# A change to a kernel

A Trainium2 kernel in raw Bass. Each change is traced through the code before it is run; then its result is given, and at the end why.

## The inputs

From the reference program:

~~~python
D_MODEL = 1024
BATCH = 1
SEQ = 256
DEPTH = 1
CHUNK = 64
N_META = 16
META_PAD = CHUNK - N_META
D_MIX = D_MODEL
GLA_HEADS = 4
GLA_VAL = D_MIX // 2
GLA_DV = GLA_VAL // GLA_HEADS
GLA_KEY = GLA_VAL // 2
GLA_DK = GLA_KEY // GLA_HEADS
GLA_GATE_RANK = 16
GLA_TAU = 16.0
SSD_INNER = D_MIX - GLA_VAL
SSD_HEADDIM = 64
SSD_HEADS = SSD_INNER // SSD_HEADDIM
SSD_GROUPS = 2
SSD_HEADS_PER_GROUP = SSD_HEADS // SSD_GROUPS
SSD_STATE = 128
SSD_CONV = 4
SSD_CONV_CH = SSD_INNER + 2 * SSD_GROUPS * SSD_STATE
IN_SPLITS = (GLA_KEY, GLA_KEY, GLA_VAL, GLA_VAL, GLA_GATE_RANK, SSD_INNER, SSD_CONV_CH, SSD_HEADS)
D_IN_PROJ = sum(IN_SPLITS)
N_EXPERTS = 32
TOP_K = 4
D_FF = D_MODEL
SWIGLU_LIMIT = 7.0
SWIGLU_ALPHA = 1.702
MOE_BLOCK = 256
DEEPNORM_ALPHA = (2.0 * DEPTH) ** 0.25
DEEPNORM_BETA = (8.0 * DEPTH) ** -0.25
LN_EPS = 1e-5
RMS_EPS = 1e-6
kernel_name = "hymba_gla_ssd_deepnorm_moe"
~~~

The reference program's inputs, by name, type and shape:

~~~text
x: float32 [1, 256, 1024]
meta_tokens: float32 [16, 1024]
ln_in_g: float32 [1024]
ln_in_b: float32 [1024]
w_in: float32 [1, 1024, 3096]
gla_w_a2: float32 [1, 16, 256]
gla_b_a: float32 [1, 256]
gla_norm_g: float32 [1, 512]
ssd_conv_w: float32 [1, 4, 1024]
ssd_conv_b: float32 [1, 1024]
ssd_dt_bias: float32 [1, 8]
ssd_a_log: float32 [1, 8]
ssd_d: float32 [1, 8]
ssd_norm_g: float32 [1, 512]
w_out: float32 [1, 1024, 1024]
ln1_g: float32 [1, 1024]
ln1_b: float32 [1, 1024]
router_w: float32 [1, 1024, 32]
router_b: float32 [1, 32]
moe_w_gate: float32 [1, 32, 1024, 1024]
moe_w_up: float32 [1, 32, 1024, 1024]
moe_b_gate: float32 [1, 32, 1024]
moe_b_up: float32 [1, 32, 1024]
moe_w_down: float32 [1, 32, 1024, 1024]
moe_b_down: float32 [1, 32, 1024]
ln2_g: float32 [1, 1024]
ln2_b: float32 [1, 1024]
~~~

## The kernel

This version passes the check below. Parts that the changes do not touch are left out, as marked.

~~~python
import concourse.bass as bass
from concourse import mybir
from contextlib import ExitStack
F32 = mybir.dt.float32
BF16 = mybir.dt.bfloat16
I32 = mybir.dt.int32
U32 = mybir.dt.uint32
ALU = mybir.AluOpType
ACT = mybir.ActivationFunctionType
AX_X = mybir.AxisListType.X
P = 128
D = 1024
KT = D // P
SEQ = 256
NT = SEQ // P
META = 16
TOK = META + SEQ
CHUNK = 64
NCH = SEQ // CHUNK
GKEY, GVAL, GH, GDK, GDV, GRANK = 256, 512, 4, 64, 128, 16
TAU = 16.0
SIN, SHD, SHEADS, SGRP, SST, NCONV = 512, 64, 8, 2, 128, 4
XBC = SIN + 2 * SGRP * SST
XC = XBC // P
NE, FF = 32, 1024
LIMIT, SALPHA = 7.0, 1.702
DN_ALPHA = 2.0 ** 0.25
LN_EPS, RMS_EPS = 1e-5, 1e-6
# ... lines 29 to 31 left out
UW = 2048
UPE = 3 * D * FF // (P * UW)
UNROLL = 4
SL = 64
NJ = SEQ // SL
MAXX = NT * P * 4 // SL
W_ORDER = [C_XBC + 256 * i for i in range(4)] + [C_K, C_V, C_V + 256, C_Q, C_Z, C_Z + 256, C_OG, C_OG + 256]
U_XBC, U_K, U_V, U_Q, U_Z, U_OG, U_OUT = 0, 4, 5, 7, 8, 10, 12
def build(nc, x, meta, ln_in_g, ln_in_b, w_in, gla_w_a2, gla_b_a, gla_norm_g, ssd_conv_w, ssd_conv_b,
          ssd_dt_bias, ssd_a_log, ssd_d, ssd_norm_g, w_out, ln1_g, ln1_b, router_w, router_b,
          w_gate, w_up, b_gate, b_up, w_down, b_down, ln2_g, ln2_b, out):
    with ExitStack() as ctx:
        def sb(name, shape, dt=F32):
            return ctx.enter_context(nc.sbuf_tensor(name, shape, dt))
        def sem(name):
            return ctx.enter_context(nc.semaphore(name))
        ring = sb("ring", [P, RING, UW])
        arena = sb("arena", [P, 19392])
        bank = [ctx.enter_context(nc.psum_tensor(f"bank{i}", [P, 512], F32)) for i in range(8)]
        def cut(at, *shape, parts=P, dt=F32):
            n = 1
            for s in shape:
                n *= s
            words = n if dt in (F32, I32, U32) else n // 2
            v = arena[0:parts, at:at + words]
            if dt is not F32:
                v = v.bitcast(dt)
            if len(shape) == 2:
                v = v.rearrange("p (a b) -> p a b", a=shape[0])
            if len(shape) == 3:
                v = v.rearrange("p (a b c) -> p a b c", a=shape[0], b=shape[1])
            return v
        xh = cut(0, NT, D)
# ... lines 65 to 71 left out
        lnbc = cut(5248, 2, D)
        normg = cut(7296, D)
        v_t = cut(8320, NT, GVAL)
        og = cut(8320, NT, GVAL)
# ... lines 76 to 81 stand in the diff
        cacc = cut(11648, 2, TOK)
        csig = cut(12192, 2, TOK)
        CT = cut(12736, SGRP, SEQ)
        xs = cut(13248, 3, SIN)
        y1 = cut(14784, NT, SIN)
        Bt = cut(15808, 3, SGRP * SST)
        Sg = cut(16576, NCH + 1, 2, GDV)
        prow = cut(16576, P, parts=72)
        w_a2e = cut(16704, GKEY, parts=25)
# ... lines 91 to 93 left out
        b_dn = cut(11648, D, parts=NE)
# ... lines 95 to 97 left out
        bparts = cut(13248, 2, FF, parts=96, dt=BF16)
        braw = cut(16576, 2, FF, parts=96)
# ... lines 100 to 104 left out
        y_s = cut(14784, 512)
        GT = cut(15296, SEQ, parts=NE)
        selG = cut(7296, 2, NT, P)
        sel = cut(7808, 2, NT, SL)
        selGT = cut(15808, SEQ)
# ... lines 110 to 112 left out
        z2 = cut(11648, NT, D)
# ... lines 114 to 128 left out
        flag_e = cut(9344, 3, NE, parts=1)
# ... lines 130 to 136 stand in the diff
            for s in shape:
                n *= s
            v = small[:, o[0]:o[0] + n]
            o[0] += n
            if len(shape) == 2:
                v = v.rearrange("p (a b) -> p a b", a=shape[0])
            return v
        stats = sm(2, 6)
        mv = sm(3, 2)
        rstd = sm(3)
        vtmp = sm(3)
        pcol = sm(72)
        dtb = sm(SHEADS)
        alog = sm(SHEADS)
        dskip = sm(SHEADS)
# ... lines 152 to 154 left out
        dt_c = sm(3, SHEADS)
        dt_w = sm(3, SHEADS)
# ... lines 157 to 165 stand in the diff
        ident = sb("ident", [P, P])
        tri = sb("tri", [P, P])
        ones = sb("ones", [P, P])
        x_in = [sem(f"x_in{t}") for t in range(NT)]
        meta_in, params_in, small_in, lnin_in, normg_in = sem("meta_in"), sem("params_in"), sem("small_in"), sem("lnin_in"), sem("normg_in")
        ln1_in, ln2_in, bias_in, late_in, out_done = sem("ln1_in"), sem("ln2_in"), sem("bias_in"), sem("late_in"), sem("out_done")
# ... lines 172 to 174 left out
        consts, zeroed, pads = sem("consts"), sem("zeroed"), sem("pads")
        pe_step, dve_step, act_step, pool_step, xstep = sem("pe_step"), sem("dve_step"), sem("act_step"), sem("pool_step"), sem("xstep")
        var_in, rstd_in, xhat = sem("var_in"), sem("rstd_in"), sem("xhat")
        pcol_ps, pcol_ok, hT_ps, hT_act, hT_dve, h_ok = sem("pcol_ps"), sem("pcol_ok"), sem("hT_ps"), sem("hT_act"), sem("hT_dve"), sem("h_ok")
        conv_ps, conv, csig_ok, silu, cT_ps, cT_ok = sem("conv_ps"), sem("conv"), sem("csig_ok"), sem("silu"), sem("cT_ps"), sem("cT_ok")
        sT_ps, sT_ok, dtT_ps, dtx_ok, dt_e, dt_ok = sem("sT_ps"), sem("sT_ok"), sem("dtT_ps"), sem("dtx_ok"), sem("dt_e"), sem("dt_ok")
        dsum_ps, dsum_ok, wx_ok, y1_ok = sem("dsum_ps"), sem("dsum_ok"), sem("wx_ok"), sem("y1_ok")
# ... lines 182 to 198 stand in the diff
                n[0] += 1
# ... lines 200 to 212 stand in the diff
        def slot(s):
            return ring[:, s, :].rearrange("p (k n) -> p k n", k=2)
        block = ctx.enter_context(nc.Block())
        @block.sync
# ... lines 217 to 228 stand in the diff
            w_used = [(conv_ps, 2), (conv_ps, 4), (conv_ps, 6), (conv_ps, 8), (k_ps, 1), (half_used, 1), (v_ps, 3), (q_ps, 1),
                      (half_used, 2), (z_ps, 2), (half_used, 3), (og_ps, 2), (wout_ps, 3), (wout_ps, 3), (wout_ps, 4), (wout_ps, 4)]
# ... lines 231 to 247 left out
            nx = sp.value_load(xcount[0:1, 0:1], min_val=0, max_val=MAXX)
            with sp.If(nx > 0):
                sp.wait_ge(list_ok, 2)
                with sp.Fori(0, nx) as i:
                    sp.wait_ge(d_ps, i + NE)
# ... lines 253 to 258 stand in the diff
            link(nc.gpsimd.memset(ident[:, :], 0.0))
            nc.gpsimd.affine_select(out=ident[:, :], in_=ident[:, :], compare_op=ALU.not_equal, fill=1.0,
                                    base=0, pattern=[[-1, P]], channel_multiplier=1).then_inc(consts, 1)
            nc.gpsimd.memset(ones[:, :], 1.0).then_inc(consts, 1)
            link(nc.gpsimd.memset(tri[:, :], 1.0 / TAU))
# ... lines 264 to 275 stand in the diff
                    dst, at = cacc[:, c % 2, :], slice(0, TOK)
                else:
                    dst, at = CT[:, c - 6, :], slice(META, TOK)
                nc.gpsimd.tensor_tensor(dst, cacc[:, c % 2, at], csig[:, c % 2, at], ALU.mult).then_inc(silu, 1)
            pool.wait_ge(cT_ok, 4)
            for t in range(NT):
                ins = nc.gpsimd.tensor_tensor(y1[:, t, :].rearrange("p (h q) -> p h q", h=SHEADS),
# ... lines 283 to 292 stand in the diff
                           channel_multiplier=0, allow_small_or_imprecise_dtypes=True).then_inc(iota_ok, 1)
# ... lines 294 to 297 left out
                                             channel_multiplier=1))
# ... lines 299 to 342 stand in the diff
                nc.scalar.activation(dst, dst, ACT.Exp, scale=-0.5).then_inc(done, 1)
            def mixT_evac(b, kt):
                nc.scalar.activation(mixT[:, kt:kt + 2, :].rearrange("p a n -> p (a n)"), b[:, :], ACT.Copy).then_inc(mixT_act, 1)
# ... lines 346 to 377 left out
            link(nc.scalar.activation(tmpf, tmpf, ACT.Exp, scale=-1.0))
# ... lines 379 to 387 stand in the diff
            nc.scalar.activation(flat(decs), bank[6][:, 32:64], ACT.Exp).then_inc(dsum_ok, 1)
            act.wait_ge(D_ps, 1)
# ... lines 390 to 395 stand in the diff
            act.wait_ge(q_ps, 1)
            nc.scalar.activation(qT[:, :, :].rearrange("p a n -> p (a n)"), bank[5][:, :], ACT.Copy, scale=GDK ** -0.5).then_inc(q_ok, 1)
            for t in range(NT):
                act.wait_ge(z_ps, t + 1)
# ... lines 400 to 435 stand in the diff
            act.dma_start(b_dn[:, :], b_down[0]).then_inc(late_in, 16)
# ... lines 437 to 442 stand in the diff
                inv_sqrt(vtmp[:, t:t + 1], rstd[:, t:t + 1], var1, t + 1, rstd1)
            for t in range(NT):
# ... lines 445 to 448 left out
                ins.then_inc(h1T_act, 1)
            act.wait_ge(top_ok, 1)
# ... lines 451 to 456 stand in the diff
            def xT_evac(n, par):
                act.wait_ge(gath_ps, n + 1)
                if not isinstance(n, int) or n >= 2:
# ... lines 460 to 471 stand in the diff
                nc.scalar.activation(hidT[:, :, :].rearrange("p c n -> p (c n)"), bank[7][:, :], ACT.Copy).then_inc(hidT_ok, 1)
# ... lines 473 to 478 left out
            act.wait_ge(list_ok, 1)
            nx = act.value_load(xcount[0:1, 0:1], min_val=0, max_val=MAXX)
            with act.If(nx > 0):
                with act.Fori(0, nx) as i:
                    xT_evac(i + (NE + 1), 0)
# ... lines 484 to 493 stand in the diff
            mm = nc.tensor.matmul
            tr = nc.tensor.transpose
# ... lines 496 to 644 left out
            def ssd_out(c):
                pe.wait_ge(Ss_ok, c + 1)
                r = CHUNK * ((c - 1) % 2)
                b = bank[(4, 1)[(c - 1) // 2]]
                for g in range(SGRP):
                    ins = mm(b[r:r + CHUNK, g * 256:(g + 1) * 256], CT[:, g, (c - 1) * CHUNK:c * CHUNK], Ss[:, c % 3, g * 256:(g + 1) * 256],
                             start=True, stop=True)
# ... lines 652 to 664 stand in the diff
                                 start=kt == 0, stop=kt == KT - 1)
                    if hf:
# ... lines 667 to 691 stand in the diff
                    for kt in kts:
                        ins = mm(b[:, :], mixT[:, kt, t * P:(t + 1) * P],
# ... lines 694 to 709 left out
            for t in range(NT):
                pe.wait_ge(h1_hat, t + 1)
                for half in range(2):
                    b = bank[((0, 5), (6, 7))[t][half]]
                    for j in range(4):
# ... lines 715 to 724 stand in the diff
            pe.wait_ge(mask_ok, 1)
            pe.wait_ge(iota_ok, 2)
# ... lines 727 to 730 left out
            mm(bank[5][0:1, 2 * NE:3 * NE], ones[:, 0:1], mask[:, 1, :], start=False, stop=True).then_inc(pos_ps, 1)
            pe.wait_ge(mask_ok, 2)
# ... lines 733 to 759 stand in the diff
                        mm(b[h * SL:(h + 1) * SL, :], oh[:, par, :], bparts[:, m, h * 512:(h + 1) * 512], start=True, stop=False)
                    for q in range(4):
                        arrived(4 * m + q)
                        for k in range(2):
                            kt = 2 * q + k
                            for h in range(2):
# ... lines 766 to 778 stand in the diff
                    ins = tr(bank[7][:, c * P:(c + 1) * P], u_c[:, c * P:(c + 1) * P], ident[:, :])
                ins.then_inc(hidT_ps, 1)
                pe.wait_ge(selGT_ok, n + 1)
                pe.wait_ge(hidT_ok, n + 1)
# ... lines 783 to 800 left out
            pe.wait_ge(bparts_ok, 1)
# ... lines 802 to 808 stand in the diff
                with pe.Fori(0, nx) as i:
# ... lines 810 to 816 stand in the diff
            ts = nc.vector.tensor_scalar
            tt = nc.vector.tensor_tensor
            stt = nc.vector.scalar_tensor_tensor
            copy = nc.vector.tensor_copy
            for b in (4, 5, 6):
                nc.vector.memset(bank[b][:, 0:NCONV - 1], 0.0).then_inc(pads, 1)
            link(nc.vector.memset(sT[:, :], 1.0))
# ... lines 824 to 834 stand in the diff
                link(last)
# ... lines 836 to 922 left out
            for t in range(NT):
                dve.wait_ge(z_sig, t + 1)
                tt(z_t[:, t, :], z_t[:, t, :], bank[(0, 5)[t]][:, :], ALU.mult).then_inc(z_ok, 1)
            for t in range(NT):
                dve.wait_ge(y_ps, 2 * t + 2)
# ... lines 928 to 938 stand in the diff
                    at = slice(g * 256, (g + 1) * 256)
                    ins = stt(z_t[:, t, at], y1[:, t, at], rry[:, 2 * t + g:2 * t + g + 1], normg[:, GVAL + g * 256:GVAL + (g + 1) * 256],
# ... lines 941 to 962 stand in the diff
                    dve.wait_ge(wout_ps, 2 * t + nb + 1)
# ... lines 964 to 1010 left out
            def select(n, e, par, j=0):
# ... lines 1012 to 1021 left out
                ts(oh[:, par, :], ones[0:96, 0:SL], eid[0:96, at], None, ALU.mult).then_inc(sel_ok, 1)
# ... lines 1023 to 1025 left out
            link(ins)
# ... lines 1027 to 1034 stand in the diff
                dve.wait_ge(g_ps, n + 1)
                ts(a_c, bank[4][:, :], LIMIT, None, ALU.min).then_inc(a_ok, 1)
                dve.wait_ge(u_ps, n + 1)
# ... lines 1038 to 1041 left out
                tt(a_c, a_c, s_c, ALU.mult).then_inc(as_ok, 1)
                dve.wait_ge(u_ok, n + 1)
                dve.wait_ge(as_ok, n + 1)
# ... lines 1045 to 1051 stand in the diff
            with dve.Fori(1, NE // UNROLL) as it:
                for k in range(UNROLL):
# ... lines 1054 to 1060 stand in the diff
                    ins.then_inc(xstep, 1)
# ... lines 1062 to 1065 left out
                for i in range(MAXX):
                    for src, dst in ((flag_e, xlf[:, 0, :]), (flag_j, xlf[:, 1, :])):
                        lx(stt(xscr, rank, float(i + 1), src[:, :, :].rearrange("p j e -> p (j e)"), ALU.is_equal, ALU.mult,
                               accum_out=dst[:, i:i + 1]))
                copy(xlist2[:, :, :], xlf[:, :, :]).then_inc(list_ok, 1)
                dve.wait_ge(list_ok, 2)
                with dve.Fori(0, nx) as i:
                    e = dve.value_load(xlist[0:1, bass.ds(i, 1)], min_val=0, max_val=NE - 1)
# ... lines 1074 to 1094 stand in the diff
def kernel(**inputs):
# ... lines 1096 to 1107 left out
~~~

## The check

Each version is built for the chip and then run in the instruction-level simulator with its race detector on. The run must end, and the outputs must be finite and agree with the reference within bounds. A version can fail by a data race, a semaphore race, a deadlock, NaN or inf, wrong values, a read of memory that it has not written, or a refusal by the build. The simulator fills memory that was never written with NaN and refuses most reads of bytes that still belong to an earlier tile.

## Change 1, to the kernel above

~~~diff
--- before.py
+++ after.py
@@ -76,6 +76,7 @@
         k_t = cut(9344, NT, GKEY)
         tmp = cut(9856, NT, GKEY)
         z_t = cut(9344, NT, SIN)
+        o_n = cut(10368, NT, GVAL)
         la = cut(10368, NT, GKEY)
         expD = cut(10880, GKEY)
         qT = cut(11136, 2, SEQ)
@@ -130,7 +131,7 @@
         flag_j = cut(9440, 3, NE, parts=1)
         xlf = cut(9536, 2, MAXX, parts=1)
         xscr = cut(9568, 3 * NE, parts=1)
-        small = sb("small", [P, 332])
+        small = sb("small", [P, 336])
         o = [0]
         def sm(*shape):
             n = 1
@@ -157,9 +158,8 @@
         decs = sm(NCH, SHEADS)
         decg = sm(8)
         ssy, sso = sm(4), sm(8)
-        rmy, rmo = sm(4), sm(8)
-        rry, rro = sm(4), sm(8)
-        rmt = sm(8)
+        rm, rr, rmt = sm(12), sm(12), sm(12)
+        rry, rro = rr[:, 0:4], rr[:, 4:12]
         vnew = sm(3)
         gmax = sm(NT)
         gsum = sm(NT)
@@ -182,17 +182,18 @@
         la_ps, la_sp, la_ok, D_ps, D_ok, kdec = sem("la_ps"), sem("la_sp"), sem("la_ok"), sem("D_ps"), sem("D_ok"), sem("kdec")
         k_ps, v_ps, v_ok, q_ps, q_ok = sem("k_ps"), sem("v_ps"), sem("v_ok"), sem("q_ps"), sem("q_ok")
         us_ps, Ss_ok, ug_ps, Sg_ok, y_ps, o_ps = sem("us_ps"), sem("Ss_ok"), sem("ug_ps"), sem("Sg_ok"), sem("y_ps"), sem("o_ps")
-        z_ps, z_sig, z_ok, og_ps, og_sig, og_ok, og_g = sem("z_ps"), sem("z_sig"), sem("z_ok"), sem("og_ps"), sem("og_sig"), sem("og_ok"), sem("og_g")
-        rms_in, y_mid, ssq_y, rms_y, mix_y, ssq_o, rms_o, mix_o = sem("rms_in"), sem("y_mid"), sem("ssq_y"), sem("rms_y"), sem("mix_y"), sem("ssq_o"), sem("rms_o"), sem("mix_o")
+        z_ps, z_sig, z_ok, og_ps, og_sig = sem("z_ps"), sem("z_sig"), sem("z_ok"), sem("og_ps"), sem("og_sig")
+        y_mid, ssq, rms_in, rms, mix_y, o_ok, mix_o = sem("y_mid"), sem("ssq"), sem("rms_in"), sem("rms"), sem("mix_y"), sem("o_ok"), sem("mix_o")
         mixT_ps, mixT_act, mixT_dve, wout_ps = sem("mixT_ps"), sem("mixT_act"), sem("mixT_dve"), sem("wout_ps")
         var1, rstd1, h1_hat, h1_ok, h1T_ps, h1T_act, h1T_dve, logit_ps = (sem("var1"), sem("rstd1"), sem("h1_hat"), sem("h1_ok"), sem("h1T_ps"),
                                                                           sem("h1T_act"), sem("h1T_dve"), sem("logit_ps"))
-        top_ok, gexp, mask_ok, pos_ps, pos_ok, GT_ps, GT_ok, acc0 = sem("top_ok"), sem("gexp"), sem("mask_ok"), sem("pos_ps"), sem("pos_ok"), sem("GT_ps"), sem("GT_ok"), sem("acc0")
-        iota_ok, bparts_ok, extra_ok, list_ok = sem("iota_ok"), sem("bparts_ok"), sem("extra_ok"), sem("list_ok")
+        top_ok, gexp, mask_ok, pos_ps, GT_ps, GT_ok = sem("top_ok"), sem("gexp"), sem("mask_ok"), sem("pos_ps"), sem("GT_ps"), sem("GT_ok")
+        iota_ok, bparts_ok, list_ok = sem("iota_ok"), sem("bparts_ok"), sem("list_ok")
         sel_ok, gath_ps, xT_ok, selT_ps, selGT_ok = sem("sel_ok"), sem("gath_ps"), sem("xT_ok"), sem("selT_ps"), sem("selGT_ok")
         g_ps, u_ps, a_ok, sig_ok, u_ok, as_ok, hid_ok = sem("g_ps"), sem("u_ps"), sem("a_ok"), sem("sig_ok"), sem("u_ok"), sem("as_ok"), sem("hid_ok")
-        hidT_ps, hidT_ok, d_ps, yd_ok, scat = sem("hidT_ps"), sem("hidT_ok"), sem("d_ps"), sem("yd_ok"), sem("scat")
-        z2_ok, rstd2, fin = sem("z2_ok"), sem("rstd2"), sem("fin")
+        hidT_ps, hidT_ok, d_ps, yd_ok = sem("hidT_ps"), sem("hidT_ok"), sem("d_ps"), sem("yd_ok")
+        scat = [sem(f"scat{t}") for t in range(NT)]
+        z2_ok, rstd2, rstd_ok, scaled, fin0, fin1 = sem("z2_ok"), sem("rstd2"), sem("rstd_ok"), sem("scaled"), sem("fin0"), sem("fin1")
         def linker(eng, s):
             n = [0]
             def link(ins):
@@ -200,13 +201,8 @@
                 ins.then_inc(s, 1)
                 eng.wait_ge(s, n[0])
             return link
-        def row(v):
-            return v[0, :].rearrange("(a n) -> a n", a=1)
-        def spread(v, n):
-            return v.broadcast_to([n, v.shape[1]]) if v.shape[0] == 1 else v
-        units = {0: w_gate, 1: w_up, 2: w_down}
         def unit_src(e, u):
-            m = units[u // (UPE // 3)]
+            m = (w_gate, w_up, w_down)[u // (UPE // 3)]
             q = u % (UPE // 3)
             return m[0, e].rearrange("(k p) n -> p k n", p=P)[:, 2 * q:2 * q + 2, :] if isinstance(e, int) else \
                 m[0, bass.ds(e, 1)].rearrange("a (k p) n -> p (a k) n", p=P)[:, 2 * q:2 * q + 2, :]
@@ -217,12 +213,28 @@
         def _(sp):
             for t in range(NT):
                 sp.dma_start(xh[:, t, :], x[0, t * P:(t + 1) * P, :]).then_inc(x_in[t], 16)
+            sp.dma_start(prow[0:8, :], ln_in_g.rearrange("(c p) -> c p", p=P)).then_inc(params_in, 16)
+            sp.dma_start(prow[8:16, :], ln_in_b.rearrange("(c p) -> c p", p=P)).then_inc(params_in, 16)
+            sp.dma_start(prow[16:48, :], ssd_conv_w[0].rearrange("j (c p) -> (j c) p", p=P)).then_inc(params_in, 16)
+            sp.dma_start(prow[48:56, :], ssd_conv_b[0].rearrange("(c p) -> c p", p=P)).then_inc(params_in, 16)
+            sp.dma_start(prow[56:64, :], ln1_g[0].rearrange("(c p) -> c p", p=P)).then_inc(params_in, 16)
+            sp.dma_start(prow[64:72, :], ln1_b[0].rearrange("(c p) -> c p", p=P)).then_inc(params_in, 16)
             for n, c0 in enumerate(W_ORDER):
                 sp.dma_start(ring[:, n, :].rearrange("p (k n) -> p k n", k=KT),
                              w_in[0, :, c0:c0 + 256].rearrange("(k p) n -> p k n", p=P)).then_inc(landed[n], 16)
                 if n == 3:
                     sp.dma_start(w_small[:, :, 0:GRANK], w_in[0, :, C_A1:C_A1 + GRANK].rearrange("(k p) n -> p k n", p=P)).then_inc(small_in, 16)
                     sp.dma_start(w_small[:, :, GRANK:24], w_in[0, :, C_DT:C_DT + SHEADS].rearrange("(k p) n -> p k n", p=P)).then_inc(small_in, 16)
+                    sp.wait_ge(zeroed, 1)
+                    sp.dma_start(w_a2e[0:GRANK, :], gla_w_a2[0]).then_inc(small_in, 16)
+                    sp.dma_start(w_a2e[24:25, :], gla_b_a).then_inc(small_in, 16)
+                    sp.dma_start(dtb, ssd_dt_bias.broadcast_to([P, SHEADS])).then_inc(small_in, 16)
+                    sp.dma_start(alog, ssd_a_log.broadcast_to([P, SHEADS])).then_inc(small_in, 16)
+                    sp.dma_start(dskip, ssd_d.broadcast_to([P, SHEADS])).then_inc(small_in, 16)
+            sp.dma_start(lnbc[:, 0, :], ln_in_g.rearrange("(a n) -> a n", a=1).broadcast_to([P, D])).then_inc(lnin_in, 16)
+            sp.dma_start(lnbc[:, 1, :], ln_in_b.rearrange("(a n) -> a n", a=1).broadcast_to([P, D])).then_inc(lnin_in, 16)
+            sp.dma_start(normg[:, 0:GVAL], gla_norm_g.broadcast_to([P, GVAL])).then_inc(normg_in, 16)
+            sp.dma_start(normg[:, GVAL:D], ssd_norm_g.broadcast_to([P, SIN])).then_inc(normg_in, 16)
             for n in range(4):
                 sp.dma_start(ring[:, U_OUT + n, :].rearrange("p (k n) -> p k n", k=KT),
                              w_out[0, :, 256 * n:256 * n + 256].rearrange("(k p) n -> p k n", p=P)).then_inc(landed[U_OUT + n], 16)
@@ -253,6 +265,8 @@
                     e = sp.value_load(xlist[0:1, bass.ds(i, 1)], min_val=0, max_val=NE - 1)
                     for u in range(UPE):
                         sp.dma_start(slot(u), unit_src(e, u)).then_inc(landed[u], 16)
+            sp.wait_ge(fin0, 1)
+            sp.dma_start(out[0, 0:P, :], z2[:, 0, :]).then_inc(out_done, 16)
         @block.gpsimd
         def _(pool):
             link = linker(pool, pool_step)
@@ -264,12 +278,6 @@
             link(nc.gpsimd.affine_select(out=tri[:, :], in_=tri[:, :], compare_op=ALU.is_gt, fill=0.0,
                                          base=0, pattern=[[-1, P]], channel_multiplier=1))
             nc.gpsimd.memset(tri[CHUNK:P, 0:CHUNK], 0.0).then_inc(consts, 1)
-            pool.wait_ge(lnin_in, 32)
-            pool.wait_ge(hT_ps, KT)
-            for t in range(NT):
-                link(nc.gpsimd.tensor_tensor(xh[:, t, :], xh[:, t, :], lnbc[:, 0, :], ALU.mult))
-                ins = nc.gpsimd.tensor_tensor(xh[:, t, :], xh[:, t, :], lnbc[:, 1, :], ALU.add)
-                ins.then_inc(h_ok, 1)
             for c in range(XC):
                 pool.wait_ge(csig_ok, c + 1)
                 if c < 6:
@@ -283,10 +291,12 @@
                                               xs[:, t, :].rearrange("p (h q) -> p h q", h=SHEADS),
                                               dskip.unsqueeze(2).broadcast_to([P, SHEADS, SHD]), ALU.mult)
             ins.then_inc(y1_ok, 1)
-            pool.wait_ge(normg_in, 32)
-            for t in range(NT):
-                pool.wait_ge(og_ok, t + 1)
-                nc.gpsimd.tensor_tensor(og[:, t, :], og[:, t, :], normg[:, 0:GVAL], ALU.mult).then_inc(og_g, 1)
+            pool.wait_ge(lnin_in, 32)
+            pool.wait_ge(hT_ps, KT)
+            for t in range(NT):
+                link(nc.gpsimd.tensor_tensor(xh[:, t, :], xh[:, t, :], lnbc[:, 0, :], ALU.mult))
+                ins = nc.gpsimd.tensor_tensor(xh[:, t, :], xh[:, t, :], lnbc[:, 1, :], ALU.add)
+                ins.then_inc(h_ok, 1)
             pool.wait_ge(y_ps, NCH)
             pool.wait_ge(o_ps, 2)
             nc.gpsimd.iota(iota[:, :, :].rearrange("p j (h s) -> p j h s", h=2), [[SL, NJ], [0, 2], [1, SL]], base=0,
@@ -299,44 +309,17 @@
             link(nc.gpsimd.memset(tri_s[:, :], 1.0))
             nc.gpsimd.affine_select(out=tri_s[:, :], in_=tri_s[:, :], compare_op=ALU.is_gt, fill=0.0, base=0, pattern=[[1, P]],
                                     channel_multiplier=-1).then_inc(iota_ok, 1)
-            pool.wait_ge(bias_in, 96)
-            pool.wait_ge(us_ps, NCH + 1)
-            link(nc.gpsimd.tensor_copy(bparts[:, :, :], braw[:, :, :]))
-            for q, times in ((1, 1), (2, 2)):
-                r = slice(NE * q, NE * (q + 1))
-                for k in range(times):
-                    link(nc.gpsimd.tensor_tensor(braw[r, :, :], braw[r, :, :], bparts[r, :, :], ALU.subtract))
-                    ins = nc.gpsimd.tensor_copy(bparts[r, :, :], braw[r, :, :])
-                    if q == 2 and k:
-                        ins.then_inc(bparts_ok, 1)
-                    else:
-                        link(ins)
             pool.wait_ge(ln1_in, 32)
-            pool.wait_ge(bparts_ok, 1)
             for t in range(NT):
                 pool.wait_ge(h1T_ps, 2 * t + 2)
                 link(nc.gpsimd.tensor_tensor(xh[:, t, :], xh[:, t, :], lnbc[:, 0, :], ALU.mult))
                 nc.gpsimd.tensor_tensor(xh[:, t, :], xh[:, t, :], lnbc[:, 1, :], ALU.add).then_inc(h1_ok, 1)
+            pool.wait_ge(scaled, 1)
+            nc.gpsimd.tensor_tensor(z2[:, 0, :], z2[:, 0, :], lnbc[:, 1, :], ALU.add).then_inc(fin0, 1)
         @block.scalar
         def _(act):
             link = linker(act, act_step)
             act.dma_start(metah[:, :], meta).then_inc(meta_in, 16)
-            act.dma_start(prow[0:8, :], ln_in_g.rearrange("(c p) -> c p", p=P)).then_inc(params_in, 16)
-            act.dma_start(prow[8:16, :], ln_in_b.rearrange("(c p) -> c p", p=P)).then_inc(params_in, 16)
-            act.dma_start(prow[16:48, :], ssd_conv_w[0].rearrange("j (c p) -> (j c) p", p=P)).then_inc(params_in, 16)
-            act.dma_start(prow[48:56, :], ssd_conv_b[0].rearrange("(c p) -> c p", p=P)).then_inc(params_in, 16)
-            act.dma_start(prow[56:64, :], ln1_g[0].rearrange("(c p) -> c p", p=P)).then_inc(params_in, 16)
-            act.dma_start(prow[64:72, :], ln1_b[0].rearrange("(c p) -> c p", p=P)).then_inc(params_in, 16)
-            act.wait_ge(zeroed, 1)
-            act.dma_start(w_a2e[0:GRANK, :], gla_w_a2[0]).then_inc(small_in, 16)
-            act.dma_start(w_a2e[24:25, :], gla_b_a).then_inc(small_in, 16)
-            act.dma_start(dtb, ssd_dt_bias.broadcast_to([P, SHEADS])).then_inc(small_in, 16)
-            act.dma_start(alog, ssd_a_log.broadcast_to([P, SHEADS])).then_inc(small_in, 16)
-            act.dma_start(dskip, ssd_d.broadcast_to([P, SHEADS])).then_inc(small_in, 16)
-            act.dma_start(lnbc[:, 0, :], ln_in_g.rearrange("(a n) -> a n", a=1).broadcast_to([P, D])).then_inc(lnin_in, 16)
-            act.dma_start(lnbc[:, 1, :], ln_in_b.rearrange("(a n) -> a n", a=1).broadcast_to([P, D])).then_inc(lnin_in, 16)
-            act.dma_start(normg[:, 0:GVAL], gla_norm_g.broadcast_to([P, GVAL])).then_inc(normg_in, 16)
-            act.dma_start(normg[:, GVAL:D], ssd_norm_g.broadcast_to([P, SIN])).then_inc(normg_in, 16)
             def inv_sqrt(src, dst, wait_for, n, done):
                 act.wait_ge(wait_for, n)
                 link(nc.scalar.activation(dst, src, ACT.Ln))
@@ -379,9 +362,6 @@
             link(nc.scalar.activation(expD[0:META, :], expD[0:META, :], ACT.Exp, scale=-1.0))
             link(nc.scalar.activation(tmpf, tmpf, ACT.Ln, bias=1.0))
             nc.scalar.activation(expD[0:META, :], expD[0:META, :], ACT.Ln, bias=1.0).then_inc(la_sp, 1)
-            act.wait_ge(h_ok, NT)
-            act.dma_start(lnbc[:, 0, :], ln1_g.broadcast_to([P, D])).then_inc(ln1_in, 16)
-            act.dma_start(lnbc[:, 1, :], ln1_b.broadcast_to([P, D])).then_inc(ln1_in, 16)
             act.wait_ge(dsum_ps, 1)
             nc.scalar.activation(flat(dt_w[:, 0:NT, :]), bank[6][:, 0:16], ACT.Exp, scale=TAU)
             nc.scalar.activation(dt_w[0:META, 2, :], bank[6][0:META, 16:24], ACT.Exp, scale=TAU)
@@ -390,6 +370,9 @@
             nc.scalar.activation(tmpf, bank[2][:, :], ACT.Exp)
             nc.scalar.activation(expD[0:META, :], bank[0][0:META, 0:GKEY], ACT.Exp)
             nc.scalar.activation(decg, bank[0][:, GKEY:GKEY + 8], ACT.Exp, scale=1.0 / TAU).then_inc(D_ok, 1)
+            act.wait_ge(h_ok, NT)
+            act.dma_start(lnbc[:, 0, :], ln1_g.broadcast_to([P, D])).then_inc(ln1_in, 16)
+            act.dma_start(lnbc[:, 1, :], ln1_b.broadcast_to([P, D])).then_inc(ln1_in, 16)
             for n, (dst, b) in enumerate(((v_t[:, 0, :], bank[5]), (v_t[:, 1, :], bank[7]), (v_m, bank[3]))):
                 act.wait_ge(v_ps, n + 1)
                 nc.scalar.activation(dst, b[0:dst.shape[0], :], ACT.Copy).then_inc(v_ok, 1)
@@ -400,36 +383,29 @@
                 act.wait_ge(kdec, 1)
                 act.wait_ge(ug_ps, 3)
                 nc.scalar.activation(z_t[:, t, :], bank[(0, 5)[t]][:, :], ACT.Sigmoid).then_inc(z_sig, 1)
-            for t in range(NT):
-                act.wait_ge(og_ps, t + 1)
-                nc.scalar.activation(og[:, t, :], bank[(6, 7)[t]][:, :], ACT.Sigmoid).then_inc(og_sig, 1)
-            scr = csig[:, :, :].rearrange("p a b -> p (a b)")
-            for t in range(NT):
-                act.wait_ge(y_mid, t + 1)
+            scr = cacc[:, :, :].rearrange("p a b -> p (a b)")
+            scr_o = csig[:, :, :].rearrange("p a b -> p (a b)")
+            for r in range(2):
+                act.wait_ge(y_mid, r + 1)
+                if r:
+                    link(last_y)
                 for g in range(SGRP):
-                    if g == 0 and t:
-                        link(ins)
-                    ins = nc.scalar.activation(scr[:, g * 256:(g + 1) * 256], y1[:, t, g * 256:(g + 1) * 256], ACT.Square,
-                                               accum_out=ssy[:, t * 2 + g:t * 2 + g + 1])
-            ins.then_inc(ssq_y, 1)
-            inv_sqrt(rmy, rry, rms_in, 1, rms_y)
-            act.wait_ge(mixT_ps, 1)
-            mixT_evac(bank[0], 4)
-            act.wait_ge(mixT_ps, 2)
-            mixT_evac(bank[5], 6)
-            act.wait_ge(ssq_y, 1)
-            for hb in range(2):
-                act.wait_ge(o_ps, hb + 1)
+                    last_y = nc.scalar.activation(scr[:, g * 256:(g + 1) * 256], y1[:, r, g * 256:(g + 1) * 256], ACT.Square,
+                                                  accum_out=ssy[:, r * 2 + g:r * 2 + g + 1])
+                act.wait_ge(o_ps, r + 1)
+                if r:
+                    link(last_y)
                 for t in range(NT):
                     for i in range(2):
-                        n = t * 4 + 2 * i + hb
-                        if hb and not (t or i):
-                            link(ins)
-                        ins = nc.scalar.activation(scr[:, (2 * t + i) * GDV:(2 * t + i + 1) * GDV], bank[3 - hb][:, t * 256 + i * P:t * 256 + (i + 1) * P], ACT.Square,
-                                                   accum_out=sso[:, n:n + 1])
-            ins.then_inc(ssq_o, 1)
-            inv_sqrt(rmo, rro, rms_in, 2, rms_o)
-            act.wait_ge(ssq_o, 1)
+                        n = t * 4 + 2 * i + r
+                        at = (2 * t + i) * GDV
+                        last_o = nc.scalar.activation(scr_o[:, at:at + GDV], bank[3 - r][:, t * 256 + i * P:t * 256 + (i + 1) * P],
+                                                      ACT.Square, accum_out=sso[:, n:n + 1])
+                if r == 0:
+                    last_y = last_o
+            last_o.then_inc(ssq, 1)
+            inv_sqrt(rm, rr, rms_in, 1, rms)
+            act.wait_ge(ssq, 1)
             act.wait_ge(y_ps, NCH)
             act.dma_start(rw[:, :, :], router_w[0].rearrange("(k p) e -> p k e", p=P)).then_inc(late_in, 16)
             act.dma_start(rb, router_b.broadcast_to([P, NE])).then_inc(late_in, 16)
@@ -437,6 +413,15 @@
             for q in range(3):
                 act.dma_start(braw[NE * q:NE * (q + 1), 0, :], b_gate[0]).then_inc(bias_in, 16)
                 act.dma_start(braw[NE * q:NE * (q + 1), 1, :], b_up[0]).then_inc(bias_in, 16)
+            def og_sigmoid(t):
+                act.wait_ge(og_ps, t + 1)
+                nc.scalar.activation(og[:, t, :], bank[(6, 7)[t]][:, :], ACT.Sigmoid).then_inc(og_sig, 1)
+            og_sigmoid(0)
+            act.wait_ge(mixT_ps, 1)
+            mixT_evac(bank[0], 4)
+            act.wait_ge(mixT_ps, 2)
+            mixT_evac(bank[5], 6)
+            og_sigmoid(1)
             act.wait_ge(mixT_ps, 3)
             mixT_evac(bank[6], 0)
             for t in range(NT):
@@ -451,6 +436,8 @@
             for t in range(NT):
                 ins = nc.scalar.activation(gate4[:, t, 0:4], top8[:, t, 0:4], ACT.Exp, bias=gmax[:, t:t + 1])
             ins.then_inc(gexp, 1)
+            act.wait_ge(GT_ps, 1)
+            nc.scalar.activation(GT, bank[6][0:NE, 0:SEQ], ACT.Copy).then_inc(GT_ok, 1)
             act.wait_ge(h1_ok, NT)
             act.dma_start(lnbc[:, 0, :], ln2_g.broadcast_to([P, D])).then_inc(ln2_in, 16)
             act.dma_start(lnbc[:, 1, :], ln2_b.broadcast_to([P, D])).then_inc(ln2_in, 16)
@@ -460,12 +447,12 @@
                     act.wait_ge(u_ps, n - 1)
                 nc.scalar.activation(xT[:, par, :, :].rearrange("p k s -> p (k s)"), bank[7][:, :], ACT.Copy).then_inc(xT_ok, 1)
             def tile(n, par, first, ahead):
-                act.wait_ge(selT_ps, n + 1)
-                nc.scalar.activation(selGT, bank[6][:, 0:SEQ], ACT.Copy).then_inc(selGT_ok, 1)
                 act.wait_ge(a_ok, n + 1)
                 nc.scalar.activation(s_c, a_c, ACT.Sigmoid, scale=SALPHA).then_inc(sig_ok, 1)
                 if ahead:
                     xT_evac(n + 1, 1 - par)
+                act.wait_ge(selT_ps, n + 1)
+                nc.scalar.activation(selGT, bank[6][:, 0:SEQ], ACT.Copy).then_inc(selGT_ok, 1)
                 act.wait_ge(hidT_ps, n + 1)
                 if not first:
                     act.wait_ge(d_ps, n)
@@ -484,10 +471,14 @@
                     tile(i + NE, 0, False, False)
             for t in range(NT):
                 inv_sqrt(vtmp[:, t:t + 1], rstd[:, t:t + 1], z2_ok, t + 1, rstd2)
-            for t in range(NT):
-                act.wait_ge(fin, t + 1)
-                act.dma_start(out[0, t * P:(t + 1) * P, :], z2[:, t, :]).then_inc(out_done, 16)
-            act.wait_ge(out_done, 16 * NT)
+                if t == 0:
+                    act.wait_ge(rstd_ok, 1)
+                    nc.scalar.activation(z2[:, 0, :], z2[:, 0, :], ACT.Copy, scale=rstd[:, 0:1]).then_inc(scaled, 1)
+            for h in range(2):
+                at = slice(h * 512, (h + 1) * 512)
+                act.wait_ge(fin1, h + 1)
+                act.dma_start(out[0, P:2 * P, at], z2[:, 1, at]).then_inc(out_done, 16)
+            act.wait_ge(out_done, 48)
         @block.tensor
         def _(pe):
             link = linker(pe, pe_step)
@@ -652,13 +643,30 @@
                 ins.then_inc(y_ps, 1)
             pe.wait_ge(silu, XC)
             pe.wait_ge(Ss_ok, 3)
-            for c in range(1, NCH + 1):
+            def gla_out(hb):
+                for c in range(1, NCH + 1):
+                    r = CHUNK * ((c - 1) % 2)
+                    t = (c - 1) // 2
+                    for i in range(2):
+                        q = qT[64 * hb:64 * hb + 64, i, (c - 1) * CHUNK:c * CHUNK]
+                        ins = mm(bank[3 - hb][r:r + CHUNK, t * 256 + i * GDV:t * 256 + (i + 1) * GDV], q,
+                                 Sg[64 * hb:64 * hb + 64, c, i, :], start=True, stop=True)
+                ins.then_inc(o_ps, 1)
+            for c in range(1, NCH):
                 ssd_out(c)
+            pe.wait_ge(Sg_ok, NCH + 1)
+            gla_out(0)
+            ssd_out(NCH)
+            gla_out(1)
+            def mix_transposes(b, src, kts):
+                for j, kt in enumerate(kts):
+                    for t in range(NT):
+                        at = (kt % 4) * P
+                        ins = tr(b[:, j * SEQ + t * P:j * SEQ + (t + 1) * P], src[:, t, at:at + P], ident[:, :])
+                ins.then_inc(mixT_ps, 1)
             for hf in range(2):
                 n = U_OG + hf
                 pe.wait_ge(landed[n], 16)
-                pe.wait_ge(Ss_ok, NCH + 1)
-                pe.wait_ge(Sg_ok, 1)
                 for t in range(NT):
                     for kt in range(KT):
                         ins = mm(bank[(6, 7)[t]][:, hf * 256:(hf + 1) * 256], hT[:, kt, META + t * P:META + (t + 1) * P], wslot(n, kt),
@@ -667,25 +675,9 @@
                         ins.then_inc(og_ps, 1)
                 if not hf:
                     ins.then_inc(half_used, 1)
-            def mix_transposes(b, src, kts):
-                for j, kt in enumerate(kts):
-                    for t in range(NT):
-                        at = (kt % 4) * P
-                        ins = tr(b[:, j * SEQ + t * P:j * SEQ + (t + 1) * P], src[:, t, at:at + P], ident[:, :])
-                ins.then_inc(mixT_ps, 1)
             pe.wait_ge(mix_y, 2)
             mix_transposes(bank[0], z_t, (4, 5))
             mix_transposes(bank[5], z_t, (6, 7))
-            pe.wait_ge(Sg_ok, NCH + 1)
-            for hb in range(2):
-                for c in range(1, NCH + 1):
-                    r = CHUNK * ((c - 1) % 2)
-                    t = (c - 1) // 2
-                    for i in range(2):
-                        q = qT[64 * hb:64 * hb + 64, i, (c - 1) * CHUNK:c * CHUNK]
-                        ins = mm(bank[3 - hb][r:r + CHUNK, t * 256 + i * GDV:t * 256 + (i + 1) * GDV], q,
-                                 Sg[64 * hb:64 * hb + 64, c, i, :], start=True, stop=True)
-                ins.then_inc(o_ps, 1)
             def out_part(t, kts, first):
                 for nb in range(2):
                     b = bank[((1, 4), (2, 3))[t][nb]]
@@ -715,10 +707,10 @@
                         kt = half * 4 + j
                         ins = tr(b[:, j * P:(j + 1) * P], xh[:, t, kt * P:(kt + 1) * P], ident[:, :])
                     ins.then_inc(h1T_ps, 1)
-            pe.wait_ge(h1T_act, NT)
-            pe.wait_ge(h1T_dve, NT)
             pe.wait_ge(late_in, 48)
             for t in range(NT):
+                pe.wait_ge(h1T_act, t + 1)
+                pe.wait_ge(h1T_dve, t + 1)
                 for kt in range(KT):
                     ins = mm(bank[4][:, t * NE:(t + 1) * NE], h1T[:, kt, t * P:(t + 1) * P], rw[:, kt, :], start=kt == 0, stop=kt == KT - 1)
             ins.then_inc(logit_ps, 1)
@@ -733,27 +725,26 @@
             for t in range(NT):
                 ins = tr(bank[6][0:NE, t * P:(t + 1) * P], gate[:, t, 0:NE], ident[:, :])
             ins.then_inc(GT_ps, 1)
-            pe.wait_ge(GT_ok, 1)
-            for t in range(NT):
-                for h in range(2):
-                    mm(bank[2 * t + h][:, :], GT[:, t * P:(t + 1) * P], b_dn[:, h * 512:(h + 1) * 512], start=True, stop=False,
-                       skip_group_check=True)
+            def start_sums():
+                pe.wait_ge(GT_ok, 1)
+                for t in range(NT):
+                    for h in range(2):
+                        mm(bank[2 * t + h][:, :], GT[:, t * P:(t + 1) * P], b_dn[:, h * 512:(h + 1) * 512], start=True, stop=False,
+                           skip_group_check=True)
             def gather(n, par):
                 pe.wait_ge(sel_ok, n + 1)
                 for kt in range(KT):
                     for t in range(NT):
                         ins = mm(bank[7][:, kt * SL:(kt + 1) * SL], xh[:, t, kt * P:(kt + 1) * P], sel[:, par, t, :], start=t == 0, stop=t == 1)
                 ins.then_inc(gath_ps, 1)
-            def scatter(n):
+            def scatter(n, t):
                 pe.wait_ge(yd_ok, n + 1)
-                for t in range(NT):
-                    for h in range(2):
-                        ins = mm(bank[2 * t + h][:, :], selGT[h * SL:(h + 1) * SL, t * P:(t + 1) * P], y_s[h * SL:(h + 1) * SL, :],
-                                 start=False, stop=False, skip_group_check=True)
-                ins.then_inc(scat, 1)
+                for h in range(2):
+                    ins = mm(bank[2 * t + h][:, :], selGT[h * SL:(h + 1) * SL, t * P:(t + 1) * P], y_s[h * SL:(h + 1) * SL, :],
+                             start=False, stop=False, skip_group_check=True)
+                ins.then_inc(scat[t], 1)
             def tile(n, par, first, unit_at, arrived, ahead, gathered):
-                pe.wait_ge(xT_ok, gathered + 1)
-                for m, (b, free, done) in enumerate(((bank[4], a_ok, g_ps), (bank[5], u_ok, u_ps))):
+                def hidden(m, b, free, done):
                     if not first:
                         pe.wait_ge(free, n)
                     for h in range(2):
@@ -766,13 +757,23 @@
                                 ins = mm(b[h * SL:(h + 1) * SL, :], xT[:, par, kt, :], slot(unit_at(4 * m + q))[:, k, h * 512:(h + 1) * 512],
                                          start=False, stop=kt == KT - 1)
                         ins.then_inc(done if q == 3 else unit_used, 1)
+                pe.wait_ge(xT_ok, gathered + 1)
+                hidden(0, bank[4], a_ok, g_ps)
+                if ahead:
+                    if not first:
+                        pe.wait_ge(hidT_ok, n)
+                    gather(n + 1, 1 - par)
                 if ahead and not first:
-                    scatter(n - 1)
+                    scatter(n - 1, 0)
+                hidden(1, bank[5], u_ok, u_ps)
+                if ahead and not first:
+                    scatter(n - 1, 1)
+                if first:
+                    start_sums()
                 for t in range(NT):
                     ins = tr(bank[6][:, t * P:(t + 1) * P], selG[:, par, t, :], ident[:, :])
                 ins.then_inc(selT_ps, 1)
                 if ahead:
-                    gather(n + 1, 1 - par)
                     pe.wait_ge(xT_ok, n + 2)
                 pe.wait_ge(hid_ok, n + 1)
                 for c in range(4):
@@ -802,7 +803,8 @@
             experts(0, True)
             with pe.Fori(1, NE // UNROLL) as it:
                 experts(it, False)
-            scatter(NE - 1)
+            for t in range(NT):
+                scatter(NE - 1, t)
             pe.wait_ge(list_ok, 1)
             nx = pe.value_load(xcount[0:1, 0:1], min_val=0, max_val=MAXX)
             with pe.If(nx > 0):
@@ -810,7 +812,8 @@
                     gather(i + (NE + 1), 0)
                     uses = 1 + NE * UPE // RING
                     tile(i + NE, 0, False, lambda u: u, lambda u: pe.wait_ge(landed[u], i * 16 + (uses + 1) * 16), False, i + (NE + 1))
-                    scatter(i + NE)
+                    for t in range(NT):
+                        scatter(i + NE, t)
         @block.vector
         def _(dve):
             link = linker(dve, dve_step)
@@ -824,11 +827,12 @@
             link(nc.vector.memset(mv[:, :, :], 1.0))
             link(nc.vector.memset(dt_x[:, :, :], 0.0))
             nc.vector.memset(w_a2e[:, :], 0.0).then_inc(zeroed, 1)
-            def refine(y, v, t, done=None):
-                link(tt(t, y, y, ALU.mult))
-                link(tt(t, t, v, ALU.mult))
-                link(ts(t, t, -0.5, 1.5, ALU.mult, ALU.add))
-                link(tt(y, y, t, ALU.mult))
+            def refine_step(k, y, v, t):
+                return (lambda: tt(t, y, y, ALU.mult), lambda: tt(t, t, v, ALU.mult), lambda: ts(t, t, -0.5, 1.5, ALU.mult, ALU.add),
+                        lambda: tt(y, y, t, ALU.mult))[k]()
+            def refine(y, v, t):
+                for k in range(4):
+                    link(refine_step(k, y, v, t))
             def moments(src, n, t):
                 for i in range(2):
                     last = nc.vector.bn_stats(stats[0:n, i, :], src[:, i * 512:(i + 1) * 512])
@@ -928,11 +932,12 @@
                 link(tt(y1[:, t, :], y1[:, t, :], bank[(4, 1)[t]][:, :], ALU.add))
                 dve.wait_ge(z_ok, t + 1)
                 tt(y1[:, t, :], y1[:, t, :], z_t[:, t, :], ALU.mult).then_inc(y_mid, 1)
-            dve.wait_ge(ssq_y, 1)
-            ts(rmy, ssy, 1.0 / 256, RMS_EPS, ALU.mult, ALU.add).then_inc(rms_in, 1)
-            dve.wait_ge(rms_y, 1)
+            dve.wait_ge(ssq, 1)
+            link(ts(rm[:, 0:4], ssy, 1.0 / 256, RMS_EPS, ALU.mult, ALU.add))
+            ts(rm[:, 4:12], sso, 1.0 / GDV, RMS_EPS, ALU.mult, ALU.add).then_inc(rms_in, 1)
+            dve.wait_ge(rms, 1)
             dve.wait_ge(rms_in, 1)
-            refine(rry, rmy, rmt[:, 0:4])
+            refine(rr, rm, rmt)
             dve.wait_ge(normg_in, 32)
             for t in range(NT):
                 for g in range(SGRP):
@@ -941,22 +946,25 @@
                               ALU.mult, ALU.mult)
                 ins.then_inc(mix_y, 1)
             for t in range(NT):
+                for h in range(GH):
+                    ins = stt(o_n[:, t, h * GDV:(h + 1) * GDV], bank[3 - h % 2][:, t * 256 + (h // 2) * GDV:t * 256 + (h // 2 + 1) * GDV],
+                              rro[:, t * 4 + h:t * 4 + h + 1], normg[:, h * GDV:(h + 1) * GDV], ALU.mult, ALU.mult)
+            ins.then_inc(o_ok, 1)
+            dve.wait_ge(o_ok, 1)
+            for t in range(NT):
                 dve.wait_ge(og_sig, t + 1)
-                tt(og[:, t, :], og[:, t, :], bank[(6, 7)[t]][:, :], ALU.mult).then_inc(og_ok, 1)
-            dve.wait_ge(ssq_o, 1)
-            ts(rmo, sso, 1.0 / GDV, RMS_EPS, ALU.mult, ALU.add).then_inc(rms_in, 1)
-            dve.wait_ge(rms_o, 1)
-            dve.wait_ge(rms_in, 2)
-            refine(rro, rmo, rmt)
-            for t in range(NT):
-                dve.wait_ge(og_g, t + 1)
-                for h in range(GH):
-                    at = slice(h * GDV, (h + 1) * GDV)
-                    ins = stt(og[:, t, at], bank[3 - h % 2][:, t * 256 + (h // 2) * GDV:t * 256 + (h // 2 + 1) * GDV],
-                              rro[:, t * 4 + h:t * 4 + h + 1], og[:, t, at], ALU.mult, ALU.mult)
-                ins.then_inc(mix_o, 1)
+                link(tt(og[:, t, :], og[:, t, :], bank[(6, 7)[t]][:, :], ALU.mult))
+                tt(og[:, t, :], og[:, t, :], o_n[:, t, :], ALU.mult).then_inc(mix_o, 1)
             dve.wait_ge(mixT_ps, 4)
             copy(mixT[:, 2:4, :].rearrange("p a n -> p (a n)"), bank[7][:, :]).then_inc(mixT_dve, 1)
+            dve.wait_ge(bias_in, 96)
+            link(copy(bparts[:, :, :], braw[:, :, :]))
+            for n in (2 * NE, NE):
+                link(tt(braw[0:n, :, :], braw[0:n, :, :], bparts[0:n, :, :], ALU.subtract))
+                ins = copy(bparts[0:n, :, :], braw[0:n, :, :])
+                if n > NE:
+                    link(ins)
+            ins.then_inc(bparts_ok, 1)
             dve.wait_ge(h_ok, NT)
             for t in range(NT):
                 for nb in range(2):
@@ -1027,8 +1035,6 @@
             flagf = flag[:, :, :].rearrange("p j e -> p (j e)")
             link(nc.vector.tensor_tensor_scan(rank, flagf, ones[0:1, 0:3 * NE], 0.0, ALU.add, ALU.mult))
             copy(xcount, rank[:, 3 * NE - 1:3 * NE]).then_inc(list_ok, 1)
-            dve.wait_ge(GT_ps, 1)
-            copy(GT, bank[6][0:NE, 0:SEQ]).then_inc(GT_ok, 1)
             def tile(n, par, first, after):
                 if after is not None:
                     select(n + 1, after, 1 - par)
@@ -1045,7 +1051,7 @@
                 stt(u_c, u_c, 1.0, a_c, ALU.add, ALU.mult).then_inc(hid_ok, 1)
                 dve.wait_ge(d_ps, n + 1)
                 if not first:
-                    dve.wait_ge(scat, n)
+                    dve.wait_ge(scat[1], n)
                 copy(y_s, bank[6][:, :]).then_inc(yd_ok, 1)
             for k in range(UNROLL):
                 tile(k, k % 2, k == 0, k + 1)
@@ -1054,7 +1060,7 @@
                     tile(it * UNROLL + k, k % 2, False, it * UNROLL + (k + 1))
             nx = dve.value_load(xcount[0:1, 0:1], min_val=0, max_val=MAXX)
             with dve.If(nx > 0):
-                dve.wait_ge(scat, NE)
+                dve.wait_ge(scat[1], NE)
                 link_x = [0]
                 def lx(ins):
                     link_x[0] += 1
@@ -1074,21 +1080,26 @@
                     j = dve.value_load(xlist2[0:1, 1, bass.ds(i, 1)], min_val=1, max_val=NJ - 1)
                     select(i + (NE + 1), e, 0, j)
                     tile(i + NE, 0, False, None)
-            dve.wait_ge(scat, nx + NE)
             dve.wait_ge(ln2_in, 32)
             for t in range(NT):
+                dve.wait_ge(scat[t], nx + NE)
                 for h in range(2):
                     at = slice(h * 512, (h + 1) * 512)
-                    link(stt(z2[:, t, at], xh[:, t, at], DN_ALPHA, bank[2 * t + h][:, :], ALU.mult, ALU.add))
+                    ins = stt(z2[:, t, at], xh[:, t, at], DN_ALPHA, bank[2 * t + h][:, :], ALU.mult, ALU.add)
+                link(ins)
                 moments(z2[:, t, :], P, t)
                 ts(vtmp[:, t:t + 1], mv[:, t, 1:2], LN_EPS, None, ALU.add).then_inc(z2_ok, 1)
-            for t in range(NT):
+                ins = stt(z2[:, t, :], z2[:, t, :], mv[:, t, 0:1], lnbc[:, 0, :], ALU.subtract, ALU.mult)
+                link(ins)
                 dve.wait_ge(rstd2, t + 1)
                 dve.wait_ge(z2_ok, t + 1)
-                refine(rstd[:, t:t + 1], vtmp[:, t:t + 1], vnew[:, t:t + 1])
-                link(ts(z2[:, t, :], z2[:, t, :], mv[:, t, 0:1], rstd[:, t:t + 1], ALU.subtract, ALU.mult))
-                link(tt(z2[:, t, :], z2[:, t, :], lnbc[:, 0, :], ALU.mult))
-                tt(z2[:, t, :], z2[:, t, :], lnbc[:, 1, :], ALU.add).then_inc(fin, 1)
+                for k in range(3):
+                    link(refine_step(k, rstd[:, t:t + 1], vtmp[:, t:t + 1], vnew[:, t:t + 1]))
+                refine_step(3, rstd[:, t:t + 1], vtmp[:, t:t + 1], vnew[:, t:t + 1]).then_inc(rstd_ok, 1)
+            dve.wait_ge(rstd_ok, NT)
+            for h in range(2):
+                at = slice(h * 512, (h + 1) * 512)
+                stt(z2[:, 1, at], z2[:, 1, at], rstd[:, 1:2], lnbc[:, 1, at], ALU.mult, ALU.add).then_inc(fin1, 1)
 _INS = ["x", "meta_tokens", "ln_in_g", "ln_in_b", "w_in", "gla_w_a2", "gla_b_a", "gla_norm_g", "ssd_conv_w", "ssd_conv_b",
         "ssd_dt_bias", "ssd_a_log", "ssd_d", "ssd_norm_g", "w_out", "ln1_g", "ln1_b", "router_w", "router_b",
         "moe_w_gate", "moe_w_up", "moe_b_gate", "moe_b_up", "moe_w_down", "moe_b_down", "ln2_g", "ln2_b"]
~~~

### Trace

1. The diff, in order.
- `o_n = cut(10368, NT, GVAL)` is added: arena words 10368..11392, over `la`, `expD` and half of `qT`.
- `small` goes from 332 to 336 words. `rm`, `rr`, `rmt` replace the separate RMS tiles.
- Semaphores are merged or dropped (`ssq`, `rms`), `scat` becomes a pair, and `o_ok`, `rstd_ok`, `scaled`, `fin0`, `fin1` are new.
- Parameter DMAs move from ACT to SP, and an output DMA is added on SP.
- Pool: the h affine moves behind `y1`; the `og` product and the `bparts` split go; a final add on `z2[:, 0]` arrives.
- ACT: the ln1 DMAs move, the squares are interleaved, the og sigmoids come later, GT is evacuated here, and the xT and selGT copies swap.
- PE: `gla_out` runs before the og matmuls, logits wait per tile, `start_sums` moves into the first tile, and gather and scatter are re-threaded.
- DVE: one RMS refinement, `o_n`, the `bparts` split, a new LayerNorm tail.

2. Small space. The old tiles are 4+8+4+8+8 = 32 words; the new ones are 3*12 = 36. Growth of 4 matches 332 to 336. `rr[:, 0:4]` and `rr[:, 4:12]` give the old widths of `rry` and `rro`.

3. DMAs on SP. `params_in` still gets 6*16 = 96. `small_in` gets 2+5 transfers, 112, as before. SP waits `zeroed` 1, raised by a DVE memset near the start of its stream with no printed wait on SP. `w_a2e` is therefore zeroed before its rows land. `lnbc` and `normg` were loaded from the start of the kernel without a wait on a reader, so loading them after the ring DMAs meets no earlier user that the old order excluded. These counts close.

4. Pool's h affine after `y1`. Can ACT block the loop? ACT waits `h_ok` 2 before evacuating v; Pool now first needs `csig_ok` 8 and `cT_ok` 4. The sigmoids lie earlier in ACT by the printed structure. The PE and DVE lines around the cT transposes are left out, so a cycle through `v_ok` cannot be shown. ACT's printed stretch between this wait and the z sigmoids has no cT evacuation.

5. ACT squares. r=0: `y_mid` 1, squares of y1[:,0] into `cacc`; `o_ps` 1, squares of bank 3 into `csig`; then `last_y = last_o`. r=1: `link(last_y)` waits for the last o square before `cacc` is reused, then `link(last_y)` waits for the y square. ACT is strict FIFO, so `csig` reuse is covered as well. Earlier Pool readers of both scratches are done: `silu` XC precedes `ssd_out`, hence `y_ps`, hence `y_mid`. While ACT reads bank 3, PE writes bank 1 (`ssd_out(4)`) and bank 2 (`gla_out(1)`): different banks. `ssq` then gates the `b_dn` DMA at 11648..12672, which covers both scratches. Closed.

6. RMS and heads. The square index is t*4+2i+r on bank 3-r, and DVE reads `rro[:, t*4+h]` with bank 3-h%2, h=2i+r. These agree. `rms_in` 1 is raised after the linked y part, and `inv_sqrt(rm, rr, rms_in, 1, rms)` sees all 12 words.

7. `o_n` against `qT`. DVE writes words 11136..11392 of `qT`. It does so after `rms`, which follows `ssq`, which follows `o_ps` 2, the last read of `qT`. `z_t` ends at 10368, so there is no overlap there. `o_ok` is waited before `o_n` is read.

8. `og` at 8320 lies over `v_t`. ACT writes it after `og_ps`, and PE passed `Sg_ok` 5 before those matmuls, so the ug products were consumed. DVE multiplies bank 6 after `og_sig` 1 while ACT may read bank 7. Two banks, no collision. `mix_o` still reaches 2.

9. Pool's iota block. It waits `y_ps` 4 and `o_ps` 2. Two orders it once had are gone: `og_ok` 2 placed it after DVE's `mix_y` reads of `normg`, and the og matmuls preceded `o_ps`. Now DVE reads `normg` (7296..8320) and PE reads `hT` possibly after Pool starts. DVE also writes `o_n` in that window. Do `iota`, `tri_s` or the tile of the omitted lines lie there? Their cuts are left out. `selG` and `sel` lie on `normg`, but DVE writes them itself, later. This stays the open risk.

10. `bparts` on DVE. First copy: all 96 partitions hold level 0. n=64: residual 1 in 0..63. n=32: residual 2 in 0..31. The three groups hold levels 2, 1, 0, and `oh` sums all three, so the order is irrelevant. Starts are partition 0; each dependent pair is linked. `xs` is free, since PE passed `Ss_ok` 5 and DVE is beyond `mixT_ps` 4. Closed.

11. PSUM before the experts. GT is copied from bank 6 by ACT, and `start_sums` waits `GT_ok` before the selG transposes write bank 6. In tile 0, `hidden(1, bank[5], ...)` could meet late DVE reads of the count columns. It comes after `gather(1)`, which waits `sel_ok` 2, raised by `select(1)` inside DVE tile 0, behind the linked flag work. `hidden(0)` writes bank 4, whose logits were consumed before the mask. Closed.

12. Expert loop, tile n=5. PE: g into bank 4; `hidT_ok` 5; `gather(6)` into bank 7, with `xT_ok` 6 already seen; `yd_ok` 5; `scatter(4,0)`; u; `scatter(4,1)`; transposes; `xT_ok` 7. ACT: `a_ok` 6, sigmoid, `gath_ps` 7, `u_ps` 5, xT copy, then `selT_ps` 6. PE raises `gath_ps` before `selT_ps`, matching ACT's new order. DVE: `select(6)`, then g, u, `hid_ok` 6, `d_ps` 6, `scat[1]` 5, `y_s`. No cycle. `selGT` is rewritten only after `selT_ps`, which follows both scatters in PE order. n=0 has no scatter and starts the sums; n=31 gathers 32, matched by `select(32)`; then `scatter(31)` for both t raises each `scat` to 32. With an extra, `scat[t]` reaches 32+nx, as the tail waits.

13. Tail. DVE t=0 reads banks 0 and 1 after `scat[0]`, while PE may write banks 2 and 3. z2[:,0] covers 11648..12672, above `b_dn`, read only in `start_sums`. z2[:,1] overlaps `bparts`, whose reads end before `scat[1]`. The centred product is linked before `rstd_ok` 1; ACT scales, Pool adds beta, SP stores after `fin0`. For t=1, `rstd_ok` 2 precedes the fused multiply-add, and two halves are stored. `out_done` is 16+32 = 48. The ScalarE page allows scale as a [128,1] pointer, so the copy's scale is legal; Pool's operands are all SBUF.

14. PE order of outputs. `gla_out(0)` into bank 3 comes after `Sg_ok` 5, but `Ss_ok` 5 is waited only inside `ssd_out(4)`. Whether bank 3 or 2 served a state product is in left-out lines. The old og guard was `Ss_ok` 5 with only `Sg_ok` 1.

15. Weighing. No printed line yields a fault. The riskiest printed new access is `o_n` over `qT`, closed by `act.wait_ge(o_ps, r + 1)` ahead of `ssq`. What remains is Pool's constants with their lost orderings (step 9), which would be a data race, and less likely a cycle through `h_ok`. A pass is the likelier forecast.

Verdict before the run: it passes the check (chance of passing: 71 in 100).

### Result

The version failed with a data race.

~~~text
RaceCondition: Single-core race (core 0)
READ(small) without proper synchronization with prior op WRITE(small) that updates small_in to 112, but this READ only waited on small_in >= 0. The prior op is SDMA packets on HWDGE queue of SP (qSPDynamicHW) engines 0,1,2,3,4,5,6,7,8,9,10,11,12,13,14,15 (#18 on engine 0).
Prior Instruction I-71 :  SP DMACopy out=[dt.float32@small_set+112:[[336, 128], [1, 8]]] in=[dt.float32@in_ssd_d_set:[[0, 128], [1, 8]]] queue=qSPDynamicHW mode=Copy oob_is_err=True cce_op=AluOpType.bypass single_packet=False ant_dge_precooked=True  update:S[small_in]+=16
Current Instruction I-545 :  PL TensorTensor wait:S[cT_ok]>=4 out=[dt.float32@arena_set+14784:[[19392, 128], [1, 512]]] in=[dt.float32@arena_set+13248:[[19392, 128], [1, 512]], dt.float32@small_set+112:[[336, 128], [1, 8], [0, 64]]] op=AluOpType.mult 
~~~

## Trying a fix

The message says that Pool's product into `y1` reads `dskip`, words 112 to 119 of `small`, after `cT_ok` 4 only, with `small_in` waited for at 0. The write is SP's `dskip` DMA, the seventh on `small_in`: 7*16 = 112. Before the change all parameter DMAs from `dtb` to `lnbc` sat in that order on ACT's queue, and Pool waited for `lnin_in` 32 before this product, so ring order likely covered `dskip`. Moving Pool's h affine, with `pool.wait_ge(lnin_in, 32)`, behind the product removed that cover. Pool needs the seventh transfer, `dskip`'s, before the read. A direct wait for 112 names the data needed and leaves the h affine late. The other moved parameters that Pool reads, both halves of `lnbc`, still have their wait; Pool no longer reads `normg`.

~~~diff
--- before.py
+++ after.py
@@ -287,4 +287,5 @@
                 nc.gpsimd.tensor_tensor(dst, cacc[:, c % 2, at], csig[:, c % 2, at], ALU.mult).then_inc(silu, 1)
             pool.wait_ge(cT_ok, 4)
+            pool.wait_ge(small_in, 112)
             for t in range(NT):
                 ins = nc.gpsimd.tensor_tensor(y1[:, t, :].rearrange("p (h q) -> p h q", h=SHEADS),
~~~

The wait counts every increment of `small_in`, so `dskip` has landed before Pool reads it. SP issues those DMAs after the fourth ring load and needs only `zeroed` 1, which does not depend on Pool, so no cycle arises. No count or space changes. The remaining risk is a second fault behind the first, above all Pool's constants near `iota`, whose ordering by `og_ok` is gone and whose addresses are left out. A pass is moderately likely. Chance of passing: 72 in 100.

The patched version passed the check.

The pass confirms that a `small_in` wait on Pool ahead of the `y1` product closes the race; the patched version was not run on a chip. The run does not test the claim that ring order covered `dskip` before, and left-out lines bear on it. That claim was also too loose: ring order alone puts no read after an earlier write, and the cover, if it was there, came from the later DMAs' completion increments that Pool waited for. The patch cures the fault with one wait and keeps the h affine behind `y1`. No other printed place needs the same repair.

## Why change 1 failed

The deciding rule is that a reader needs behind it the DMA's full completion count, or that of a later DMA of the same queue on the same engines. The kernel before change 1 had no printed `small_in` wait on Pool either. What likely protected the read was the later `lnin_in` pair on ACT's queue: by the Trainium skill's DMA page, each engine's increment lands after that engine's earlier writes, and with 128-partition operands these DMAs use 16 engines. On a chip stale words are possible; the early issue makes them improbable.

The trace in hindsight. Step 4 took the moved Pool block and asked only whether it could cause a cycle. It never listed what the departing `pool.wait_ge(lnin_in, 32)` had covered for the instruction now ahead of it. Step 3 counted `small_in` as 112 and ended with "These counts close", without asking which engines read `dtb`, `alog` and `dskip`, and through which wait.

The printed code shows the gap: `dskip.unsqueeze(2)` is an input of the Pool product, and no `small_in` wait is printed in Pool's stream. Whether `cT_ok` carried `small_in` rested on left-out lines, so before the run this could only have been held as a strong suspicion.

Step 15's "No printed line yields a fault" is false, since the racing read is a printed line. The step did name a data race as the remaining risk, but for the iota block of step 9. The patched version keeps that order and was accepted, so the simulator found no fault there. Step 5 has a harmless slip: `b_dn` ends at word 12672, while the scratch in `csig` runs to 12704, so `b_dn` does not cover all of it.

To carry over. When a block is moved later on an engine together with its waits, check every operand of the instructions now ahead of it, DMA-loaded constants included, for a completion wait of their own. A wait on a later DMA of the same queue may have been covering them silently.
